# A change to a kernel

A Trainium2 kernel in Tile for eight cores. Each change is traced through the code before it is run; then its result is given, and at the end why.

## The inputs

From the reference program:

~~~python
D_MODEL = 1024
BATCH = 1
SEQ = 512
DEPTH = 2
N_HEADS = 16
N_KV_HEADS = 4
HEAD_DIM = 64
GROUP = N_HEADS // N_KV_HEADS
ATTN_WIDTH = N_HEADS * HEAD_DIM
KV_WIDTH = N_KV_HEADS * HEAD_DIM
WINDOW = 128
BLOCK = 128
ATTN_IN = 2 * ATTN_WIDTH + 2 * KV_WIDTH
POOL_WIDTH = D_MODEL
POOL_WINDOWS = (2, 4, 8, 16)
N_POOL_GROUPS = len(POOL_WINDOWS)
POOL_GC = POOL_WIDTH // N_POOL_GROUPS
POOL_IN = 2 * POOL_WIDTH
N_MIXERS = 2
N_A = (DEPTH + 1) // 2
N_B = DEPTH // 2
EPS = 1e-6
CHUNK = 64
Q_BLOCK = 128
ROPE_THETA = 10000.0
SB_HEAD_DIM = 64
SB_WIDTH = D_MODEL // 2
SB_HEADS = SB_WIDTH // SB_HEAD_DIM
DF_HEAD_DIM = 64
DF_WIDTH = D_MODEL - SB_WIDTH
DF_HEADS = DF_WIDTH // (2 * DF_HEAD_DIM)
MIX_WIDTH = SB_WIDTH + DF_WIDTH
PROJ_WIDTH = 3 * SB_WIDTH + 3 * DF_WIDTH
D_FF = 4 * D_MODEL
_drawn_inputs = setup_float32
def setup_float32(seed=0):
    out = dict(first_inputs(seed))
    for name, value in second_inputs(seed + 1).items():
        if name != "x":
            out[name + "_2"] = value
    return out
def setup_float32(seed=0):
    import zlib
    import numpy as np
    out = dict(_drawn_inputs(seed))
    spreads = {}
    factors = {'attn_sinks': 8.0,
     'attn_norm_2': 4.056,
     'subln_norm_2': 7.766,
     'lam_q2_2': 8.0,
     'mlp_norm_2': 3.682,
     'final_norm_2': 2.845}
    for name, (base, spread) in spreads.items():
        noise = np.random.default_rng([zlib.crc32(name.encode()), seed]).standard_normal(out[name].shape)
        drawn = base * np.exp(spread * noise) if base else spread * noise
        out[name] = __import__('jax').numpy.asarray(drawn.astype(out[name].dtype))
    for name, factor in factors.items():
        out[name] = (out[name] * factor).astype(out[name].dtype)
    return out
def setup_inputs():
    return {k: jnp.asarray(v).astype(jnp.bfloat16) for k, v in setup_float32(0).items()}
~~~

## The kernel

This version passes the check below.

~~~python
import math
import ml_dtypes
import numpy as np
import concourse.bass as bass
from concourse import mybir
BF = mybir.dt.bfloat16
F32 = mybir.dt.float32
F16 = mybir.dt.float16
A = mybir.ActivationFunctionType
O = mybir.AluOpType
AX = mybir.AxisListType
G8 = [list(range(8))]
NEG = -1.0e9
EPS = 1e-6
P = 128
T = 256
NCH = 2
bf16 = ml_dtypes.bfloat16
def input_shard_spec():
    R = ("core_a", "core_b", "hbm")
    return {
        "attn_w_out": (None, None, R),
        "attn_sinks": (None, R),
        "pool_w_out": (None, None, R),
        "pool_scale": (None, R),
        "final_g": (R,),
        "w_o_2": (None, None, R),
        "attn_norm_2": (None, R),
        "mlp_norm_2": (None, R),
        "w_ff1_2": (None, None, R),
        "w_ff2_2": (None, R, None),
        "final_norm_2": (R,),
    }
def _tables():
    k = np.arange(128)[:, None]
    q = np.arange(128)[None, :]
    t = {}
    t["ident"] = np.eye(128)
    m_prev_qk = np.where(k.T > q.T, 0.0, NEG)
    m_cur_qk = np.where(k.T <= q.T, 0.0, NEG)
    t["swa_qk"] = np.concatenate([m_prev_qk, m_cur_qk], 1)
    diag = np.where(k < q, 0.0, NEG)
    full = np.full((128, 128), NEG)
    zero = np.zeros((128, 128))
    t["sb_m"] = np.concatenate([diag, zero, full, diag], 1)
    t["ntri"] = np.where(k >= q, -1.0, 0.0)
    t["nones"] = -np.ones((128, 128))
    t["ones"] = np.ones((128, 128))
    rot = np.zeros((128, 128))
    for m in range(2):
        for f in range(64):
            if f < 32:
                rot[64 * m + f + 32, 64 * m + f] = -1.0
            else:
                rot[64 * m + f - 32, 64 * m + f] = 1.0
    t["rot"] = rot
    names = list(t)
    offs, o = {}, 0
    for n in names:
        offs[n] = (o, t[n].shape[1])
        o += t[n].shape[1]
    big = np.concatenate([t[n] for n in names], 1).astype(bf16)
    inv = 1.0 / (10000.0 ** (np.arange(0, 64, 2, dtype=np.float32) / 64))
    ang = np.arange(512, dtype=np.float32)[:, None] * inv[None, :]
    ang = np.concatenate([ang, ang], -1)
    cos = np.tile(np.cos(ang).T, (2, 1)).astype(np.float32)
    sin = np.tile(np.sin(ang).T, (2, 1)).astype(np.float32)
    kcs = np.stack([cos, sin], 1).astype(np.float16)
    qcs = np.zeros((2, 128, 2, 2, 128), np.float16)
    df_qk = np.zeros((2, 128, 2, 256), np.float32)
    for par in range(2):
        for c in range(2):
            s = c * 256 + par * 128
            qcs[par, :, c, 0] = cos[:, s:s + 128] * 0.125
            qcs[par, :, c, 1] = sin[:, s:s + 128] * 0.125
        qa = par * 128 + np.arange(128)
        ka = np.arange(256)
        ok = (ka[None, :] // 64) <= (qa[:, None] // 64)
        mm = np.where(ok, 0.0, NEG)
        df_qk[par, :, 0] = mm
    pool = np.zeros((4, 128, 3, 128), np.float32)
    for gi, w in enumerate((2, 4, 8, 16)):
        for qq in range(128):
            for j in range(w):
                if qq - j >= 0:
                    pool[gi, qq - j, 0, qq] += 1.0 / min(qq + 1, w)
                    pool[gi, qq - j, 1, qq] += 1.0 / w
                else:
                    pool[gi, 128 + qq - j, 2, qq] += 1.0 / w
            pool[gi, qq, 0, qq] -= 1.0
            pool[gi, qq, 1, qq] -= 1.0
    return big, offs, kcs, qcs, df_qk[:, :, 0].astype(bf16), pool.astype(np.float16)
def kernel(tc, ins, outs):
    nc = tc.nc
    out = outs[0]
    V, S, PE, GP, SY = nc.vector, nc.scalar, nc.tensor, nc.gpsimd, nc.sync
    big, offs, kcs_np, qcs_np, dfqk_np, pool_np = _tables()
    d_big = nc.inline_tensor(big, name="c_big")
    d_id16 = nc.inline_tensor(np.eye(128, dtype=np.float16), name="c_id16")
    d_kcs = nc.inline_tensor(kcs_np, name="c_kcs")
    d_qcs = nc.inline_tensor(qcs_np, name="c_qcs")
    d_dfqk = nc.inline_tensor(dfqk_np, name="c_dfqk")
    d_pool = nc.inline_tensor(pool_np, name="c_pool")
    pid = SY.partition_id()
    par = pid % 2
    hd = pid // 2
    vpar = V.partition_id() % 2
    from contextlib import ExitStack
    es = ExitStack()
    const = es.enter_context(tc.sbuf_pool(name="const", bufs=1))
    wp = es.enter_context(tc.sbuf_pool(name="wp", bufs=1))
    act = es.enter_context(tc.sbuf_pool(name="act", bufs=1))
    gat = es.enter_context(tc.sbuf_pool(name="gat", bufs=1))
    ps = es.enter_context(tc.psum_pool(name="ps", bufs=1))
    def PS(c, shape, dt=F32, name="ps"):
        return ps.tile(shape, dt, tag=f"p{c}", bufs=4, name=name)
    def W(c, shape, dt, name, tag=None, bufs=1):
        return act.tile(shape, dt, tag=f"{tag or name}_{c}", bufs=bufs, name=name)
    def G(c, shape, dt, name, tag=None, bufs=1):
        return gat.tile(shape, dt, tag=f"{tag or name}_{c}", bufs=bufs, name=name)
    class Bank:
        def __init__(self):
            self.first = None
        def mm(self, o, lhsT, rhs):
            i = PE.matmul(o, lhsT=lhsT, rhs=rhs, start=self.first is None, stop=True, skip_group_check=True)
            if self.first is None:
                self.first = i
            else:
                tc.add_manual_dep(
                    i.ins, self.first.ins.name,
                    mybir.DependencyInfo(mybir.DependencyClass.NoSync, mybir.DependencyReason.DATA),
                    reason="psum bank start",
                )
            return i
    S.preload_act_table_set("natural_log_exp_and_others")
    xt = wp.tile([P, 4, 1024], BF, tag="f2", bufs=2, name="xt")
    xv = ins["x"][0].rearrange("(b p) f -> p b f", p=P)
    cb = const.tile([P, big.shape[1]], BF, name="cb")
    g0b = const.tile([P, 8], BF, name="g0b")
    SY.dma_start(out=cb[:, 0:P], in_=d_big[:, 0:P])
    SY.dma_start(out=xt[:, 0, :], in_=xv[:, 0, :])
    g0r = const.tile([8, P], BF, name="g0r")
    SY.dma_start(out=g0r[:], in_=ins["norm_g"][0, :].rearrange("(k p) -> k p", p=P))
    SY.dma_start(out=xt[:, 1, :], in_=xv[:, 1, :])
    def C(n):
        o, w = offs[n]
        return cb[:, o:o + w]
    id16 = const.tile([P, P], F16, name="id16")
    ident = C("ident")
    ones = C("ones")
    w0 = wp.tile([P, 8, 384], BF, tag="f2", bufs=2, name="w0")
    w0v = ins["attn_w_in"][0].rearrange("(k p) c -> p k c", p=P)
    SY.dma_start(out=w0[:, :, 0:128], in_=w0v[:, :, bass.ds(pid * 128, 128)])
    SY.dma_start(out=w0[:, :, 128:192], in_=w0v[:, :, bass.ds(hd * 64 + 1024, 64)])
    SY.dma_start(out=w0[:, :, 192:256], in_=w0v[:, :, bass.ds(hd * 64 + 1280, 64)])
    SY.dma_start(out=w0[:, :, 256:384], in_=w0v[:, :, bass.ds(pid * 128 + 1536, 128)])
    SY.dma_start(out=xt[:, 2, :], in_=xv[:, 2, :])
    SY.dma_start(out=xt[:, 3, :], in_=xv[:, 3, :])
    SY.dma_start(out=cb[:, P:], in_=d_big[:, P:])
    SY.dma_start(out=id16[:], in_=d_id16[:, :])
    cols = const.tile([P, 16], BF, name="cols")
    def colload(j, ap1d):
        SY.dma_start(out=cols[:, j:j + 1], in_=ap1d.unsqueeze(1))
    sinkb = const.tile([P, 2], BF, name="sinkb")
    SY.dma_start(out=sinkb[:], in_=ins["attn_sinks"][0:1, :].to_broadcast([P, 2]))
    xob = wp.tile([P, 4, P], BF, name="xob")
    SY.dma_start(out=xob[:], in_=xv[:, :, bass.ds(pid * 128, 128)])
    colload(0, ins["norm_g"][1, bass.ds(pid * 128, 128)])
    colload(1, ins["final_g"][:])
    for j, n in ((2, "attn_norm_2"), (4, "mlp_norm_2"), (8, "subln_norm_2")):
        SY.dma_start(out=cols[:, j:j + 2], in_=ins[n].rearrange("l p -> p l"))
    colload(6, ins["final_norm_2"][:])
    colload(7, ins["pool_scale"][0, :])
    wu = wp.tile([P, 8, 256], BF, tag="f1", bufs=2, name="wu")
    wpv = ins["pool_w_in"][0].rearrange("(k p) c -> p k c", p=P)
    SY.dma_start(out=wu[:], in_=wpv[:, :, bass.ds(hd * 256, 256)])
    wmix = wp.tile([P, 2, P], BF, name="wmix")
    SY.dma_start(
        out=wmix[:],
        in_=ins["pool_w_mix"][0].rearrange("g (t p) d -> p (g t) d", p=P)[:, bass.ds(hd * 2, 2), bass.ds(par * 128, 128)],
    )
    wout0 = wp.tile([P, 8, P], BF, name="wout0")
    SY.dma_start(out=wout0[:], in_=ins["attn_w_out"][0].rearrange("(k p) c -> p k c", p=P))
    wz = wp.tile([P, 8, P], BF, name="wz")
    SY.dma_start(out=wz[:], in_=wpv[:, :, bass.ds(pid * 128 + 1024, 128)])
    bandm = const.tile([P, 3, P], F16, name="bandm")
    SY.dma_start(out=bandm[:], in_=d_pool[bass.ds(hd, 1)].rearrange("o p a q -> p (o a) q"))
    wout1 = wp.tile([P, 8, P], BF, name="wout1")
    SY.dma_start(out=wout1[:], in_=ins["pool_w_out"][0].rearrange("(k p) c -> p k c", p=P))
    kcs = const.tile([P, 2, 512], F16, name="kcs")
    qcs = const.tile([P, 2, 2, P], F16, name="qcs")
    dfqk = const.tile([P, 256], BF, name="dfqk")
    lamb = const.tile([P, 2, 4, 64], BF, name="lamb")
    def tables():
        SY.dma_start(out=kcs[:], in_=d_kcs[:, :, :])
        SY.dma_start(out=qcs[:], in_=d_qcs[bass.ds(par, 1)].rearrange("o p c a q -> p (o c) a q"))
        SY.dma_start(out=dfqk[:], in_=d_dfqk[bass.ds(par, 1)].rearrange("o p k -> p (o k)"))
        for i, n in enumerate(("lam_q1_2", "lam_k1_2", "lam_q2_2", "lam_k2_2")):
            SY.dma_start(out=lamb[:, :, i, :], in_=ins[n][0:2, :].unsqueeze(0).to_broadcast([P, 2, 64]))
    W2, WDF, WSB, F1, F2 = [], [], [], [], []
    chain = []
    def late(i):
        if len(chain) > 1:
            tc.add_manual_dep(
                i.ins, chain[-2].ins.name,
                mybir.DependencyInfo(mybir.DependencyClass.Sync, mybir.DependencyReason.DATA),
                reason="paced weight load",
            )
        chain.append(i)
    for l in range(2):
        w2 = wp.tile([P, 8, 576], BF, tag="w2", name=f"w2_{l}")
        wv = ins["w_in_2"][l].rearrange("(k p) c -> p k c", p=P)
        for dst, n, off in (
            (0, 64, pid * 64), (64, 64, pid * 64 + 512), (384, 64, pid * 64 + 1024),
            (256, 128, hd * 128 + 1536), (128, 128, hd * 128 + 2048), (448, 128, hd * 128 + 2560),
        ):
            late(SY.dma_start(out=w2[:, :, dst:dst + n], in_=wv[:, :, bass.ds(off, n)]))
        W2.append(w2)
        if l == 0:
            tables()
        wsb = wp.tile([P, 4, P], BF, tag="wsb", name=f"wsb_{l}")
        SY.dma_start(out=wsb[:], in_=ins["w_o_2"][l, 0:512, :].rearrange("(q g) c -> q g c", g=4))
        WSB.append(wsb)
        wdf = wp.tile([P, 4, P], BF, tag="wdf", name=f"wdf_{l}")
        late(SY.dma_start(out=wdf[:], in_=ins["w_o_2"][l, 512:1024, :].rearrange("(h p) c -> p h c", p=P)))
        WDF.append(wdf)
        f1 = wp.tile([P, 8, 512], BF, tag="f1", bufs=2, name=f"f1_{l}")
        f1v = ins["w_ff1_2"][l].rearrange("(k p) c -> p k c", p=P)
        for k in range(0, 8, 2):
            late(SY.dma_start(out=f1[:, k:k + 2, :], in_=f1v[:, k:k + 2, :]))
        F1.append(f1)
        f2 = wp.tile([P, 4, 1024], BF, tag="f2", bufs=2, name=f"f2_{l}")
        f2v = ins["w_ff2_2"][l].rearrange("(k p) c -> p k c", p=P)
        for k in range(4):
            late(SY.dma_start(out=f2[:, k, :], in_=f2v[:, k, :]))
        F2.append(f2)
    colf = const.tile([P, 16], F32, name="colf")
    V.tensor_copy(colf[:, 0:10], cols[:, 0:10])
    g_n1, g_f, g_fn, g_ps = colf[:, 0:1], colf[:, 1:2], colf[:, 6:7], colf[:, 7:8]
    g_an = [colf[:, 2:3], colf[:, 3:4]]
    g_mn = [colf[:, 4:5], colf[:, 5:6]]
    gfan = const.tile([P, 1], F32, name="gfan")
    V.tensor_tensor(gfan[:], g_f, g_an[0], O.mult)
    gsub = const.tile([P, 2], F32, name="gsub")
    linit = [0.8 - 0.6 * math.exp(-0.3 * l) for l in range(2)]
    for l in range(2):
        V.tensor_scalar(gsub[:, l:l + 1], colf[:, 8 + l:9 + l], 1.0 - linit[l], None, O.mult)
    eps = const.tile([P, 1], F32, name="eps")
    V.memset(eps[:], EPS)
    sinkf = const.tile([P, 2], F32, name="sinkf")
    V.tensor_copy(sinkf[:], sinkb[:])
    nsink = const.tile([P, 2], F32, name="nsink")
    V.tensor_scalar(nsink[:], sinkf[:], -1.0, None, O.mult)
    onesb = const.tile([8, P], BF, name="onesb")
    V.memset(onesb[:], 1.0)
    ones16 = const.tile([P, P], F16, name="ones16")
    V.memset(ones16[:], 1.0)
    lamv = const.tile([P, 2, 2], F32, name="lamv")
    ljunk = const.tile([P, 64], F32, name="ljunk")
    lame = const.tile([P, 2, 2], F32, name="lame")
    nlam = const.tile([P, 2], F32, name="nlam")
    def lam_setup():
        for l in range(2):
            for i in range(2):
                V.tensor_tensor_reduce(
                    ljunk[:], lamb[:, l, 2 * i, :], lamb[:, l, 2 * i + 1, :], op0=O.mult, op1=O.add,
                    scale=1.0, scalar=0.0, accum_out=lamv[:, l, i:i + 1],
                )
        S.activation(lame[:], lamv[:], A.Exp)
        for l in range(2):
            V.scalar_tensor_tensor(
                nlam[:, l:l + 1], lame[:, l, 1:2], -linit[l], lame[:, l, 0:1], O.add, O.subtract
            )
    turn = [0, 0]
    def stream(c):
        turn[c] ^= 1
        return f"m{c}{turn[c]}"
    def bcast(dst, src, strm, sizes=None, **how):
        with tc.collective(replica_groups=G8, shared_outs=[dst], sems=1, stream=strm) as cc:
            (recv,) = cc.sems
            inc = cc.remote_dma_broadcast_einops(dst, src, remote_sem=recv, sizes=sizes, **how)
            cc.wait_inc(recv, inc, acquire=[dst])
    def big_g(c, name, dt=F16):
        return G(c, [P, 8, T], dt, name, tag="hG", bufs=3)
    def ag(src, c, tag, dt=F16):
        g = big_g(c, f"{tag}G", dt)
        bcast(g[:], src, stream(c), repeat="R p f -> S p R f")
        return g
    def send_sums(c, rows):
        n = len(rows)
        pt = PS(c, [1, n, T], name="sums")
        bk = Bank()
        for i, src in enumerate(rows):
            sq = W(c, [P, T], BF, "sq", bufs=2)
            S.activation(sq[:], src, A.Square)
            bk.mm(pt[:, i, :], ones[:, 0:1], sq[:])
        sb = W(c, [1, n * T], BF, "srow", tag="srow" if n == 1 else "ho")
        V.tensor_copy(sb[:], pt[:].rearrange("o n t -> o (n t)"))
        g = G(c, [8, n * T], BF, "sG", tag="sG" if n == 1 else "sbG", bufs=2 if n == 1 else 1)
        bcast(g[:], sb[:], f"s{c}", repeat="R p f -> S (R p) f")
        return g
    def sum_ps(c, g, i):
        pt = PS(c, [P, T + 2], name="sumps")
        bk = Bank()
        bk.mm(pt[:, 0:T], onesb[:], g[:, i * T:(i + 1) * T])
        for b in range(2):
            bk.mm(pt[:, T + b:T + b + 1], g[:, i * T + b * P:i * T + (b + 1) * P], onesb[:, 0:1])
        return pt
    def ln_ms(c, pt, n=T + 2):
        l = W(c, [P, T + 2], F32, "lnms", bufs=2)
        S.activation(l[:, 0:n], pt[:, 0:n], A.Ln, scale=1.0 / 1024, bias=eps[:])
        return l
    def expn(c, l, k, n=T + 2):
        r = W(c, [P, T + 2], F32, "rr", bufs=2)
        S.activation(r[:, 0:n], l[:, 0:n], A.Exp, scale=-k)
        return r
    def sigmoid_of(c, zp, rB):
        z = W(c, [P, T], F32, "gz", tag="xfg")
        V.tensor_tensor(z[:], zp, rB, O.mult)
        zc = W(c, [P, T], F32, "gzc")
        V.tensor_scalar(zc[:], z[:], -40.0, None, O.max)
        S.activation(zc[:], zc[:], A.Exp, scale=-1.0)
        S.activation(zc[:], zc[:], A.Ln, bias=1.0)
        S.activation(zc[:], zc[:], A.Exp, scale=-1.0)
        gate = W(c, [P, T], F16, "gate", tag="t1")
        V.tensor_tensor(gate[:], z[:], zc[:], O.mult)
        return gate
    X = [None, None]
    hT, rd = [None, None], [None, None]
    g0t = PS(0, [P, 8], BF, name="g0t")
    PE.transpose(g0t[:], g0r[:], ident[0:8, 0:8])
    V.tensor_copy(g0b[:], g0t[:])
    def l0_prep(c):
        hT[c] = big_g(c, "hT")
        rd[c] = W(c, [P, 2, P], F16, "rd", tag="qn2")
        for b in range(2):
            B = 2 * c + b
            junk = W(c, [P, 1024], BF, "xjunk", tag="pD")
            S.activation(junk[:], xt[:, B, :], A.Square, accum_out=ss[:, B:B + 1])
            S.activation(r0[:, B:B + 1], ss[:, B:B + 1], A.Ln, scale=1.0 / 1024, bias=eps[:])
            S.activation(r0[:, B:B + 1], r0[:, B:B + 1], A.Exp, scale=-0.5)
            V.tensor_scalar(rd[c][:, b, :], ident, r0[:, B:B + 1], None, O.mult)
            pt = PS(c, [P, 8, P], BF, name="tr")
            for k in range(8):
                PE.transpose(pt[:, k, :], xt[:, B, k * P:(k + 1) * P], ident)
            sl = slice(b * P, (b + 1) * P)
            V.tensor_tensor(hT[c][:, :, sl], pt[:], g0b[:].unsqueeze(2).to_broadcast([P, 8, P]), O.mult)
    ss = const.tile([P, 4], F32, name="ss")
    r0 = const.tile([P, 4], F32, name="r0")
    kA = wp.tile([64, 512], F16, name="kA")
    vA = wp.tile([P, 4, 64], F16, name="vA")
    def l0_attn(c):
        pss = PS(c, [P, T], name="pss")
        PE.matmul(pss[:], lhsT=ones16[:], rhs=rd[c][:], start=True, stop=True)
        rB = W(c, [P, T + 2], F32, "rr", bufs=2)
        S.activation(rB[:, 0:T], pss[:], A.Copy)
        pa = PS(c, [P, 2, T], name="l0p")
        bk = Bank()
        for m in range(2):
            for k in range(8):
                bk.mm(pa[:, m, :], w0[:, k, m * P:(m + 1) * P], hT[c][:, k, :])
        qa = W(c, [64, 2, T], F16, "qa", tag="rlD")
        for h in range(2):
            hs = slice(h * 64, h * 64 + 64)
            V.scalar_tensor_tensor(qa[0:64, h, :], pa[hs, 0, :], 0.125, rB[hs, 0:T], O.mult, O.mult)
        V.tensor_tensor(kA[0:64, c * T:(c + 1) * T], pa[0:64, 1, :], rB[0:64, 0:T], O.mult)
        vT = W(c, [P, T], F16, "vT", tag="kn")
        V.tensor_tensor(vT[64:128, :], pa[64:128, 1, :], rB[64:128, 0:T], O.mult)
        pz = PS(c, [P, T], name="l0z")
        bk = Bank()
        for k in range(8):
            bk.mm(pz[:], w0[:, k, 256:384], hT[c][:, k, :])
        for b in range(2):
            pv = PS(c, [P, 64], F16, name="pv")
            PE.transpose(pv[:], vT[64:128, b * P:(b + 1) * P], id16[64:128, 64:128])
            S.activation(vA[:, 2 * c + b, :], pv[:], A.Copy)
        pn = [None, None]
        for b in range(2):
            B = 2 * c + b
            k0 = max(B - 1, 0) * P
            nk = (B + 1) * P - k0
            sc = PS(c, [P, 2, T], name="sc0")
            bk = Bank()
            bk.mm(sc[:, :, T - nk:T], ident, C("swa_qk")[:, T - nk:T].unsqueeze(1).to_broadcast([P, 2, nk]))
            for h in range(2):
                bk.mm(sc[:, h, T - nk:T], qa[0:64, h, b * P:(b + 1) * P], kA[0:64, k0:k0 + nk])
            mx = W(c, [P, 2], F32, f"mx{b}")
            V.tensor_reduce(mx[:], sc[:, :, T - nk:T], AX.X, O.max)
            nm = W(c, [P, 2], F32, f"nm{b}")
            V.scalar_tensor_tensor(nm[:], mx[:], -1.0, nsink[:], O.mult, O.min)
            es = W(c, [P, 2], F32, f"es{b}")
            V.tensor_tensor(es[:], nm[:], sinkf[:], O.add)
            S.activation(es[:], es[:], A.Exp)
            pr = W(c, [P, 2, T], F16, f"pr{b}", tag=("onD", "relu")[b])
            lsum = W(c, [P, 2], F32, f"ls{b}")
            for h in range(2):
                S.activation(
                    pr[:, h, T - nk:T], sc[:, h, T - nk:T], A.Exp, bias=nm[:, h:h + 1], accum_out=lsum[:, h:h + 1]
                )
            V.tensor_tensor(lsum[:], lsum[:], es[:], O.add)
            V.reciprocal(lsum[:], lsum[:])
            pn[b] = W(c, [P, 2, T], F16, f"pn{b}", tag=("yr", "bt")[b])
            for h in range(2):
                V.tensor_scalar(pn[b][:, h, T - nk:T], pr[:, h, T - nk:T], lsum[:, h:h + 1], None, O.mult)
        gate = sigmoid_of(c, pz[:], rB[:, 0:T])
        og = W(c, [P, T], F16, "og", tag="t2")
        for b in range(2):
            B = 2 * c + b
            kbs = [(0, B - 1), (1, B)] if B > 0 else [(1, B)]
            s0 = kbs[0][0]
            tp = PS(c, [P, 2, 2, P], F16, name="tp0")
            for s, kb in kbs:
                for h in range(2):
                    PE.transpose(tp[:, s, h, :], pn[b][:, h, s * P:(s + 1) * P], id16[:])
            pT = W(c, [P, 2, 2, P], F16, "pT0", tag="pT")
            S.activation(pT[:, s0:2], tp[:, s0:2], A.Copy)
            po = PS(c, [P, P], name="po0")
            for h in range(2):
                bk = Bank()
                for s, kb in kbs:
                    bk.mm(po[64 * h:64 * h + 64, :], vA[:, kb, :], pT[:, s, h, :])
            V.tensor_tensor(og[:, b * P:(b + 1) * P], po[:], gate[:, b * P:(b + 1) * P], O.mult)
        return ag(og[:], c, "oG")
    def new_x(c, y, gs, rows_extra=None, r2=None, rprev=None, dt=F16):
        xo = X[c]
        x = W(c, [P, T], F32, "x", bufs=2)
        xs = W(c, [P, T], dt, "xs", bufs=2)
        if rprev is not None:
            V.tensor_tensor(x[:], y, xo[:], O.add)
            V.scalar_tensor_tensor(xs[:], x[:], gs, rprev, O.mult, O.mult)
        else:
            xg = W(c, [P, T], F32, "xg")
            V.tensor_scalar(xg[:], xo[:], gs, None, O.mult)
            if r2 is not None:
                t = W(c, [P, T], F32, "yr")
                V.tensor_tensor(t[:], y, r2, O.mult)
                y = t[:]
            V.scalar_tensor_tensor(xs[:], y, gs, xg[:], O.mult, O.add)
        X[c] = x
        hg = ag(xs[:], c, "hG", dt)
        if rprev is None:
            V.tensor_tensor(x[:], y, xo[:], O.add)
        rows = [x[:]]
        if rows_extra is not None:
            x2 = W(c, [P, T], F32, "xfg")
            V.tensor_scalar(x2[:], x[:], rows_extra, None, O.mult)
            rows.append(x2[:])
        sg = send_sums(c, rows)
        return hg, sg
    def proj_out(c, w, g):
        py = PS(c, [P, T], name="py")
        bk = Bank()
        for k in range(8):
            bk.mm(py[:], w[:, k, :], g[:, k, :])
        return py
    wc = wp.tile([P, 8, P], F16, name="wc")
    def pool_setup():
        wuT = act.tile([P, 2, 8, P], BF, tag="f4k_1", bufs=1, name="wuT")
        for t in range(2):
            pt = PS(1, [P, 8, P], BF, name="wtr")
            for k in range(8):
                PE.transpose(pt[:, k, :], wu[:, k, t * P:(t + 1) * P], ident)
            S.activation(wuT[:, t], pt[:], A.Copy)
        for hlf in range(2):
            pt = PS(1, [P, 4, P], name="wcp")
            bk = Bank()
            for k in range(4):
                for t in range(2):
                    bk.mm(pt[:, k, :], wuT[:, t, hlf * 4 + k, :], wmix[:, t, :])
            S.activation(wc[:, hlf * 4:hlf * 4 + 4, :], pt[:], A.Copy)
    def own_x(c):
        pt = PS(c, [P, 2, P], BF, name="xtr")
        for b in range(2):
            PE.transpose(pt[:, b, :], xob[:, 2 * c + b, :], ident)
        X[c] = W(c, [P, T], F32, "x", bufs=2)
        S.activation(X[c][:], pt[:].rearrange("p b q -> p (b q)"), A.Copy)
    um = wp.tile([P, 4, P], F16, name="um")
    def l1_pool(c, hg, sg):
        pz = PS(c, [P, T], name="l1z")
        bk = Bank()
        for k in range(8):
            bk.mm(pz[:], wz[:, k, :], hg[:, k, :])
        pu = PS(c, [P, 2, P], name="pu")
        bk = Bank()
        for b in range(2):
            for k in range(8):
                bk.mm(pu[:, b, :], hg[:, k, b * P:(b + 1) * P], wc[:, k, :])
        lp = W(c, [P, T + 2], F32, "lp")
        S.activation(lp[:], sum_ps(c, sg, 0)[:], A.Ln, scale=1.0 / 1024, bias=eps[:])
        r = W(c, [P, T + 2], F32, "rp")
        S.activation(r[:], lp[:], A.Exp, scale=-0.5)
        gate = sigmoid_of(c, pz[:], r[:, 0:T])
        for b in range(2):
            V.tensor_scalar(um[:, 2 * c + b, :], pu[:, b, :], r[:, T + b:T + b + 1], None, O.mult)
        pp = PS(c, [P, 2, P], name="pp1")
        bk = Bank()
        for b in range(2):
            B = 2 * c + b
            bk.mm(pp[:, b, :], um[:, B, :], bandm[:, 0 if B == 0 else 1, :])
            if B > 0:
                bk.mm(pp[:, b, :], um[:, B - 1, :], bandm[:, 2, :])
        og = W(c, [P, T], F16, "og1", tag="t2")
        V.scalar_tensor_tensor(og[:], pp[:].rearrange("p b q -> p (b q)"), g_ps, gate[:], O.mult, O.mult)
        return ag(og[:], c, "oG"), lp, r
    kS = [wp.tile([64, 512], F16, name=f"kS{l}") for l in range(2)]
    kD = [wp.tile([P, 512], F16, name=f"kD{l}") for l in range(2)]
    vt = [wp.tile([P, 4, 192], F16, name=f"vt{l}") for l in range(2)]
    def l2_attn(l, c, hg, get_r):
        w2 = W2[l]
        nb = 2 * c + 2
        nh = nb // 2
        ho = W(c, [P, 8, P], F16, "ho")
        V.tensor_copy(ho[:], hg[:, :, bass.ds(vpar * 128, 128)])
        pa = PS(c, [P, 2, T], name="l2a")
        bk = Bank()
        for m in (1, 0):
            for k in range(8):
                bk.mm(pa[:, m, :], w2[:, k, m * P:(m + 1) * P], hg[:, k, :])
        pq = PS(c, [P, P], name="l2q")
        bk = Bank()
        for k in range(8):
            bk.mm(pq[:], w2[:, k, 256:384], ho[:, k, :])
        r = get_r()
        rB = r[:, 0:T]
        rq = W(c, [P, P], F32, "rq")
        V.tensor_copy(rq[:], r[:, bass.ds(vpar * 128, 128)])
        kn = W(c, [P, T], F16, "kn")
        V.tensor_tensor(kn[:], pa[:, 1, :], rB, O.mult)
        qn = W(c, [P, P], F16, "qn")
        V.tensor_tensor(qn[:], pq[:], rq[:], O.mult)
        qS = W(c, [64, T], F16, "qS")
        V.scalar_tensor_tensor(qS[:], pa[0:64, 0, :], 0.125, rB[0:64], O.mult, O.mult)
        V.tensor_tensor(kS[l][:, c * T:(c + 1) * T], pa[64:128, 0, :], rB[64:128], O.mult)
        pr = PS(c, [P, 3, P], name="l2r")
        bk = Bank()
        bk.mm(pr[:, 0:2, :], C("rot"), kn[:])
        bk.mm(pr[:, 2, :], C("rot"), qn[:])
        z = [None] * nh
        zb = [Bank() for _ in range(nh)]
        for hh in reversed(range(nh)):
            z[hh] = PS(c, [P, 2, T], name="zS")
            if hh == nh - 1:
                zb[hh].mm(z[hh][:], ident, C("sb_m"))
            for j in range(2):
                jj = 2 * hh + j
                zb[hh].mm(z[hh][:, j, :], kS[l][:, jj * P:(jj + 1) * P], qS[:])
        t1 = W(c, [P, T], F16, "t1")
        t2 = W(c, [P, T], F16, "t2")
        V.tensor_tensor(t1[:], kn[:], kcs[:, 0, c * T:(c + 1) * T], O.mult)
        V.tensor_tensor(t2[:], pr[:, 0:2, :].rearrange("p b q -> p (b q)"), kcs[:, 1, c * T:(c + 1) * T], O.mult)
        V.tensor_tensor(kD[l][:, c * T:(c + 1) * T], t1[:], t2[:], O.add)
        t3 = W(c, [P, P], F16, "t3")
        t4 = W(c, [P, P], F16, "t4")
        V.tensor_tensor(t3[:], qn[:], qcs[:, c, 0, :], O.mult)
        V.tensor_tensor(t4[:], pr[:, 2, :], qcs[:, c, 1, :], O.mult)
        qD = W(c, [P, P], F16, "qD")
        V.tensor_tensor(qD[:], t3[:], t4[:], O.add)
        nm = W(c, [P, 2], F32, "nmD")
        ls = W(c, [P, 2], F32, "lsD")
        scs = [PS(c, [P, nb * P], name="scD") for m in range(2)]
        pD = W(c, [P, 2, nb * P], F16, "pD")
        for m in range(2):
            hs = slice(64 * m, 64 * m + 64)
            bk = Bank()
            bk.mm(scs[m][:, (nb - 2) * P:nb * P], ident, dfqk[:])
            bk.mm(scs[m][:], qD[hs, :], kD[l][hs, 0:nb * P])
            V.tensor_reduce(nm[:, m:m + 1], scs[m][:], AX.X, O.max)
            V.tensor_scalar(nm[:, m:m + 1], nm[:, m:m + 1], -1.0, None, O.mult)
            S.activation(pD[:, m, :], scs[m][:], A.Exp, bias=nm[:, m:m + 1], accum_out=ls[:, m:m + 1])
        V.reciprocal(ls[:], ls[:])
        V.tensor_tensor(ls[:, 1:2], ls[:, 1:2], nlam[:, l:l + 1], O.mult)
        aD = W(c, [P, nb * P], F16, "aD")
        V.tensor_scalar(aD[:], pD[:, 0, :], ls[:, 0:1], None, O.mult)
        V.scalar_tensor_tensor(aD[:], pD[:, 1, :], ls[:, 1:2], aD[:], O.mult, O.add)
        pvv = PS(c, [P, 2, 192], name="l2v")
        bk = Bank()
        for b in range(2):
            for k in range(8):
                bk.mm(pvv[:, b, :], hg[:, k, b * P:(b + 1) * P], w2[:, k, 384:576])
        for b in range(2):
            S.activation(vt[l][:, 2 * c + b, :], pvv[:, b, :], A.Copy, scale=r[:, T + b:T + b + 1])
        e = W(c, [P, nb, T], F32, "eS", tag="f4k")
        sp = W(c, [P, nb, T], F16, "sp")
        wS = W(c, [P, nb, T], F16, "wS")
        for hh in reversed(range(nh)):
            sl = slice(2 * hh, 2 * hh + 2)
            V.tensor_scalar(e[:, sl, :], z[hh][:], 40.0, None, O.min)
            S.activation(e[:, sl, :], e[:, sl, :], A.Exp)
            S.activation(e[:, sl, :], e[:, sl, :], A.Ln, bias=1.0)
            V.scalar_tensor_tensor(sp[:, sl, :], z[hh][:], 60000.0, e[:, sl, :], O.min, O.max)
        for hh in reversed(range(nh)):
            for j in reversed(range(2 * hh, 2 * hh + 2)):
                for jj in reversed(range(j + 1, nb)):
                    zb[hh].mm(z[hh][:, j - 2 * hh, :], C("nones"), sp[:, jj, :])
                zb[hh].mm(z[hh][:, j - 2 * hh, :], C("ntri"), sp[:, j, :])
            S.activation(wS[:, 2 * hh:2 * hh + 2, :], z[hh][:], A.Exp)
        at = PS(c, [P, nb, P], F16, name="atD")
        for j in range(nb):
            PE.transpose(at[:, j, :], aD[:, j * P:(j + 1) * P], id16[:])
        aT = W(c, [P, nb, P], F16, "aT", tag="pT")
        S.activation(aT[:], at[:], A.Copy)
        D = PS(c, [P, P], name="polD")
        bk = Bank()
        for j in range(nb):
            bk.mm(D[:], vt[l][:, j, 64:192], aT[:, j, :])
        sq = W(c, [P, P], BF, "sqD")
        S.activation(sq[:], D[:], A.Square)
        pn = PS(c, [P, P], name="pnD")
        PE.matmul(pn[:], lhsT=ones, rhs=sq[:], start=True, stop=True)
        rs = W(c, [P, P], F32, "rsD")
        S.activation(rs[:], pn[:], A.Ln, scale=1.0 / 128, bias=eps[:])
        S.activation(rs[:], rs[:], A.Exp, scale=-0.5)
        do = W(c, [P, P], F16, "do")
        V.scalar_tensor_tensor(do[:], D[:], gsub[:, l:l + 1], rs[:], O.mult, O.mult)
        dG = G(c, [P, 8, P], F16, "dG")
        bcast(dG[:], do[:], stream(c), repeat="R p f -> S p R f")
        po = PS(c, [64, T], name="poS")
        bk = Bank()
        for j in reversed(range(nb)):
            bk.mm(po[:], vt[l][:, j, 0:64], wS[:, j, :])
        so = W(c, [64, T], F16, "so")
        V.tensor_copy(so[:], po[:])
        sbG = G(c, [P, 4, T], F16, "sbG")
        bcast(sbG[:], so[:], stream(c), sizes={"p": 16}, repeat="R (p g) f -> S (R p) g f")
        return sbG, dG
    def l2_out(l, c, sbG, dG):
        py = PS(c, [P, T], name="py2")
        bk = Bank()
        for h in range(4):
            bk.mm(py[:], WDF[l][:, h, :], dG[:, 2 * h:2 * h + 2, :])
        for g in range(4):
            bk.mm(py[:], WSB[l][:, g, :], sbG[:, g, :])
        return py
    def mlp(l, c, hg, sg):
        u = W(c, [P, 4, T], BF, "u", tag="k2a")
        for m2 in range(2):
            pa = PS(c, [P, 2, T], name="ff1")
            bk = Bank()
            for m in range(2):
                for k in range(8):
                    bk.mm(pa[:, m, :], F1[l][:, k, (2 * m2 + m) * P:(2 * m2 + m + 1) * P], hg[:, k, :])
            rr = W(c, [P, 2, T], F16, "relu")
            S.activation(rr[:], pa[:], A.Relu)
            V.tensor_tensor(u[:, 2 * m2:2 * m2 + 2, :], rr[:], rr[:], O.mult)
        r2 = expn(c, ln_ms(c, sum_ps(c, sg, 0)), 1.0)
        pay = W(c, [P, 8, T], BF, "pay", tag="f4k")
        for n2 in range(4):
            pb = PS(c, [P, 2, T], name="ff2")
            bk = Bank()
            for n in range(2):
                for k in range(4):
                    bk.mm(pb[:, n, :], F2[l][:, k, (2 * n2 + n) * P:(2 * n2 + n + 1) * P], u[:, k, :])
            if n2 % 2 == 0:
                S.activation(pay[:, 2 * n2:2 * n2 + 2, :], pb[:], A.Copy)
            else:
                V.tensor_copy(pay[:, 2 * n2:2 * n2 + 2, :], pb[:])
        parts = big_g(c, "red", BF)
        bcast(parts[:], pay[:], stream(c), rearrange="R p S f -> S p R f")
        return parts, r2
    def mlp_sum(c, parts):
        py = PS(c, [P, T], name="pysum")
        bk = Bank()
        for R in range(8):
            bk.mm(py[:], ident, parts[:, R, :])
        return py
    def final(c, hg, sg):
        pts = []
        for b in range(2):
            pt = PS(c, [P, 8, P], F16, name="ftr")
            for k in range(8):
                PE.transpose(pt[:, k, :], hg[:, k, b * P:(b + 1) * P], id16[:])
            pts.append(pt)
        r = expn(c, ln_ms(c, sum_ps(c, sg, 0)), 0.5)
        for b in range(2):
            ot = W(c, [P, 1024], BF, "ot", tag=("k2a", "pD")[b])
            col = r[:, T + b:T + b + 1]
            flat = pts[b][:].rearrange("p k f -> p (k f)")
            V.tensor_scalar(ot[:, 0:512], flat[:, 0:512], col, None, O.mult)
            S.activation(ot[:, 512:1024], flat[:, 512:1024], A.Copy, scale=col)
            s = c * T + b * P
            SY.dma_start(out=out[0, s:s + P, :], in_=ot[:])
    def r_first(c, sg, lp):
        la = ln_ms(c, sum_ps(c, sg, 0))
        e0 = expn(c, la, 1.0)
        rx = W(c, [P, T + 2], F32, "rx")
        S.activation(rx[:], la[:], A.Exp, scale=-0.5)
        t = W(c, [P, T + 2], F32, "bt")
        V.tensor_tensor(t[:], sum_ps(c, sg, 1)[:], e0[:], O.mult)
        lb = ln_ms(c, t)
        V.tensor_tensor(lb[:], lb[:], la[:], O.add)
        V.tensor_tensor(lb[:], lb[:], lp[:], O.subtract)
        r = expn(c, lb, 0.5)
        x3 = W(c, [P, T], F32, "x", bufs=2)
        V.scalar_tensor_tensor(x3[:], X[c][:], g_f, rx[:, 0:T], O.mult, O.mult)
        X[c] = x3
        return r
    l0_prep(0)
    l0_prep(1)
    og, st = [None, None], [None, None]
    for c in range(2):
        og[c] = l0_attn(c)
        own_x(c)
    pool_setup()
    for c in range(2):
        st[c] = new_x(c, proj_out(c, wout0, og[c])[:], g_n1, dt=BF)
    lam_setup()
    lps = [None, None]
    for c in range(2):
        o, lps[c], r = l1_pool(c, *st[c])
        st[c] = new_x(c, proj_out(c, wout1, o)[:], gfan[:], rows_extra=g_f, rprev=r[:, 0:T])
    for l in range(2):
        for c in range(2):
            hg, sg = st[c]
            if l == 0:
                gr = lambda: r_first(c, sg, lps[c])
            else:
                gr = lambda: expn(c, ln_ms(c, sum_ps(c, sg, 0)), 0.5)
            gg = l2_attn(l, c, hg, gr)
            st[c] = new_x(c, l2_out(l, c, *gg)[:], g_mn[l])
        nxt = g_an[1] if l == 0 else g_fn
        for c in range(2):
            parts, r2 = mlp(l, c, *st[c])
            st[c] = new_x(c, mlp_sum(c, parts)[:], nxt, r2=r2[:, 0:T])
    for c in range(2):
        final(c, *st[c])
    es.close()
~~~

## The check

Each version is built for the chip and then run in the instruction-level simulator with its race detector on. The run must end, and the outputs must be finite and agree with the reference within bounds. A version can fail by a data race, a semaphore race, a deadlock, NaN or inf, wrong values, a read of memory that it has not written, or a refusal by the build. The simulator fills memory that was never written with NaN and refuses most reads of bytes that still belong to an earlier tile. Tile gives a tile its slot at its first write; tiles of one tag take their slots in the order in which the code first writes them, while other ready work may be reordered; a deadlock over slots is found when the kernel is built.

## Change 1, to the kernel above

~~~diff
--- before.py
+++ after.py
@@ -40,9 +40,7 @@
     m_cur_qk = np.where(k.T <= q.T, 0.0, NEG)
     t["swa_qk"] = np.concatenate([m_prev_qk, m_cur_qk], 1)
     diag = np.where(k < q, 0.0, NEG)
-    full = np.full((128, 128), NEG)
-    zero = np.zeros((128, 128))
-    t["sb_m"] = np.concatenate([diag, zero, full, diag], 1)
+    t["sb_m"] = diag
     t["ntri"] = np.where(k >= q, -1.0, 0.0)
     t["nones"] = -np.ones((128, 128))
     t["ones"] = np.ones((128, 128))
@@ -142,6 +140,7 @@
     g0r = const.tile([8, P], BF, name="g0r")
     SY.dma_start(out=g0r[:], in_=ins["norm_g"][0, :].rearrange("(k p) -> k p", p=P))
     SY.dma_start(out=xt[:, 1, :], in_=xv[:, 1, :])
+    SY.dma_start(out=xt[:, 2, :], in_=xv[:, 2, :])
     def C(n):
         o, w = offs[n]
         return cb[:, o:o + w]
@@ -153,9 +152,8 @@
     SY.dma_start(out=w0[:, :, 0:128], in_=w0v[:, :, bass.ds(pid * 128, 128)])
     SY.dma_start(out=w0[:, :, 128:192], in_=w0v[:, :, bass.ds(hd * 64 + 1024, 64)])
     SY.dma_start(out=w0[:, :, 192:256], in_=w0v[:, :, bass.ds(hd * 64 + 1280, 64)])
+    SY.dma_start(out=xt[:, 3, :], in_=xv[:, 3, :])
     SY.dma_start(out=w0[:, :, 256:384], in_=w0v[:, :, bass.ds(pid * 128 + 1536, 128)])
-    SY.dma_start(out=xt[:, 2, :], in_=xv[:, 2, :])
-    SY.dma_start(out=xt[:, 3, :], in_=xv[:, 3, :])
     SY.dma_start(out=cb[:, P:], in_=d_big[:, P:])
     SY.dma_start(out=id16[:], in_=d_id16[:, :])
     cols = const.tile([P, 16], BF, name="cols")
@@ -247,6 +245,8 @@
         V.tensor_scalar(gsub[:, l:l + 1], colf[:, 8 + l:9 + l], 1.0 - linit[l], None, O.mult)
     eps = const.tile([P, 1], F32, name="eps")
     V.memset(eps[:], EPS)
+    eps2 = const.tile([P, 1], F32, name="eps2")
+    V.memset(eps2[:], EPS * EPS)
     sinkf = const.tile([P, 2], F32, name="sinkf")
     V.tensor_copy(sinkf[:], sinkb[:])
     nsink = const.tile([P, 2], F32, name="nsink")
@@ -430,7 +430,7 @@
             V.scalar_tensor_tensor(xs[:], x[:], gs, rprev, O.mult, O.mult)
         else:
             xg = W(c, [P, T], F32, "xg")
-            V.tensor_scalar(xg[:], xo[:], gs, None, O.mult)
+            GP.tensor_scalar(xg[:], xo[:], gs, None, O.mult)
             if r2 is not None:
                 t = W(c, [P, T], F32, "yr")
                 V.tensor_tensor(t[:], y, r2, O.mult)
@@ -537,21 +537,26 @@
         bk.mm(pr[:, 2, :], C("rot"), qn[:])
         z = [None] * nh
         zb = [Bank() for _ in range(nh)]
+        zw = [2 * T] * (nh - 1) + [T + P]
+        def zcol(j):
+            o = (j % 2) * T
+            return o, (P if j == nb - 1 else T)
         for hh in reversed(range(nh)):
-            z[hh] = PS(c, [P, 2, T], name="zS")
+            z[hh] = PS(c, [P, 2 * T], name="zS")
             if hh == nh - 1:
-                zb[hh].mm(z[hh][:], ident, C("sb_m"))
-            for j in range(2):
-                jj = 2 * hh + j
-                zb[hh].mm(z[hh][:, j, :], kS[l][:, jj * P:(jj + 1) * P], qS[:])
+                zb[hh].mm(z[hh][:, 0:P], ident, C("sb_m"))
+                zb[hh].mm(z[hh][:, T:T + P], ident, C("sb_m"))
+            for j in range(2 * hh, 2 * hh + 2):
+                o, n = zcol(j)
+                zb[hh].mm(z[hh][:, o:o + n], kS[l][:, j * P:(j + 1) * P], qS[:, T - n:T])
         t1 = W(c, [P, T], F16, "t1")
         t2 = W(c, [P, T], F16, "t2")
-        V.tensor_tensor(t1[:], kn[:], kcs[:, 0, c * T:(c + 1) * T], O.mult)
+        GP.tensor_tensor(t1[:], kn[:], kcs[:, 0, c * T:(c + 1) * T], O.mult)
         V.tensor_tensor(t2[:], pr[:, 0:2, :].rearrange("p b q -> p (b q)"), kcs[:, 1, c * T:(c + 1) * T], O.mult)
         V.tensor_tensor(kD[l][:, c * T:(c + 1) * T], t1[:], t2[:], O.add)
         t3 = W(c, [P, P], F16, "t3")
         t4 = W(c, [P, P], F16, "t4")
-        V.tensor_tensor(t3[:], qn[:], qcs[:, c, 0, :], O.mult)
+        GP.tensor_tensor(t3[:], qn[:], qcs[:, c, 0, :], O.mult)
         V.tensor_tensor(t4[:], pr[:, 2, :], qcs[:, c, 1, :], O.mult)
         qD = W(c, [P, P], F16, "qD")
         V.tensor_tensor(qD[:], t3[:], t4[:], O.add)
@@ -569,9 +574,9 @@
             S.activation(pD[:, m, :], scs[m][:], A.Exp, bias=nm[:, m:m + 1], accum_out=ls[:, m:m + 1])
         V.reciprocal(ls[:], ls[:])
         V.tensor_tensor(ls[:, 1:2], ls[:, 1:2], nlam[:, l:l + 1], O.mult)
-        aD = W(c, [P, nb * P], F16, "aD")
-        V.tensor_scalar(aD[:], pD[:, 0, :], ls[:, 0:1], None, O.mult)
-        V.scalar_tensor_tensor(aD[:], pD[:, 1, :], ls[:, 1:2], aD[:], O.mult, O.add)
+        dl = W(c, [P, 2, P], F16, "dl")
+        for m in range(2):
+            V.tensor_scalar(dl[:, m, :], id16[:], ls[:, m:m + 1], None, O.mult)
         pvv = PS(c, [P, 2, 192], name="l2v")
         bk = Bank()
         for b in range(2):
@@ -579,24 +584,28 @@
                 bk.mm(pvv[:, b, :], hg[:, k, b * P:(b + 1) * P], w2[:, k, 384:576])
         for b in range(2):
             S.activation(vt[l][:, 2 * c + b, :], pvv[:, b, :], A.Copy, scale=r[:, T + b:T + b + 1])
-        e = W(c, [P, nb, T], F32, "eS", tag="f4k")
-        sp = W(c, [P, nb, T], F16, "sp")
-        wS = W(c, [P, nb, T], F16, "wS")
+        e = W(c, [P, nh, 2 * T], F32, "eS", tag="f4k")
+        sp = W(c, [P, nh, 2 * T], BF, "sp")
+        wS = W(c, [P, nh, 2 * T], F16, "wS")
         for hh in reversed(range(nh)):
-            sl = slice(2 * hh, 2 * hh + 2)
-            V.tensor_scalar(e[:, sl, :], z[hh][:], 40.0, None, O.min)
-            S.activation(e[:, sl, :], e[:, sl, :], A.Exp)
-            S.activation(e[:, sl, :], e[:, sl, :], A.Ln, bias=1.0)
-            V.scalar_tensor_tensor(sp[:, sl, :], z[hh][:], 60000.0, e[:, sl, :], O.min, O.max)
+            n = zw[hh]
+            S.activation(e[:, hh, 0:n], z[hh][:, 0:n], A.Abs)
+            S.activation(e[:, hh, 0:n], e[:, hh, 0:n], A.Exp, scale=-1.0)
+            S.activation(e[:, hh, 0:n], e[:, hh, 0:n], A.Ln, bias=1.0)
+            V.scalar_tensor_tensor(sp[:, hh, 0:n], z[hh][:, 0:n], 0.0, e[:, hh, 0:n], O.max, O.add)
         for hh in reversed(range(nh)):
             for j in reversed(range(2 * hh, 2 * hh + 2)):
+                o, n = zcol(j)
                 for jj in reversed(range(j + 1, nb)):
-                    zb[hh].mm(z[hh][:, j - 2 * hh, :], C("nones"), sp[:, jj, :])
-                zb[hh].mm(z[hh][:, j - 2 * hh, :], C("ntri"), sp[:, j, :])
-            S.activation(wS[:, 2 * hh:2 * hh + 2, :], z[hh][:], A.Exp)
-        at = PS(c, [P, nb, P], F16, name="atD")
+                    oo, m = zcol(jj)
+                    zb[hh].mm(z[hh][:, o + n - m:o + n], C("nones"), sp[:, jj // 2, oo:oo + m])
+                zb[hh].mm(z[hh][:, o:o + n], C("ntri"), sp[:, hh, o:o + n])
+            S.activation(wS[:, hh, 0:zw[hh]], z[hh][:, 0:zw[hh]], A.Exp)
+        at = PS(c, [P, nb, P], name="atD")
+        bk = Bank()
         for j in range(nb):
-            PE.transpose(at[:, j, :], aD[:, j * P:(j + 1) * P], id16[:])
+            for m in range(2):
+                bk.mm(at[:, j, :], pD[:, m, j * P:(j + 1) * P], dl[:, m, :])
         aT = W(c, [P, nb, P], F16, "aT", tag="pT")
         S.activation(aT[:], at[:], A.Copy)
         D = PS(c, [P, P], name="polD")
@@ -616,8 +625,9 @@
         bcast(dG[:], do[:], stream(c), repeat="R p f -> S p R f")
         po = PS(c, [64, T], name="poS")
         bk = Bank()
-        for j in reversed(range(nb)):
-            bk.mm(po[:], vt[l][:, j, 0:64], wS[:, j, :])
+        for j in reversed(range(nb - 1)):
+            bk.mm(po[:], vt[l][:, j, 0:64], wS[:, j // 2, (j % 2) * T:(j % 2) * T + T])
+        bk.mm(po[:, P:T], vt[l][:, nb - 1, 0:64], wS[:, nh - 1, T:T + P])
         so = W(c, [64, T], F16, "so")
         V.tensor_copy(so[:], po[:])
         sbG = G(c, [P, 4, T], F16, "sbG")
@@ -680,18 +690,19 @@
             s = c * T + b * P
             SY.dma_start(out=out[0, s:s + P, :], in_=ot[:])
     def r_first(c, sg, lp):
-        la = ln_ms(c, sum_ps(c, sg, 0))
-        e0 = expn(c, la, 1.0)
-        rx = W(c, [P, T + 2], F32, "rx")
-        S.activation(rx[:], la[:], A.Exp, scale=-0.5)
+        s0 = sum_ps(c, sg, 0)
         t = W(c, [P, T + 2], F32, "bt")
-        V.tensor_tensor(t[:], sum_ps(c, sg, 1)[:], e0[:], O.mult)
-        lb = ln_ms(c, t)
-        V.tensor_tensor(lb[:], lb[:], la[:], O.add)
+        V.tensor_scalar(t[:], s0[:], EPS, None, O.mult)
+        V.tensor_tensor(t[:], sum_ps(c, sg, 1)[:], t[:], O.add)
+        lb = W(c, [P, T + 2], F32, "lnms", bufs=2)
+        S.activation(lb[:], t[:], A.Ln, scale=1.0 / 1024, bias=eps2[:])
         V.tensor_tensor(lb[:], lb[:], lp[:], O.subtract)
         r = expn(c, lb, 0.5)
+        rx = W(c, [P, T + 2], F32, "rx")
+        S.activation(rx[:, 0:T], s0[:, 0:T], A.Ln, scale=1.0 / 1024, bias=eps[:])
+        S.activation(rx[:, 0:T], rx[:, 0:T], A.Exp, scale=-0.5)
         x3 = W(c, [P, T], F32, "x", bufs=2)
-        V.scalar_tensor_tensor(x3[:], X[c][:], g_f, rx[:, 0:T], O.mult, O.mult)
+        GP.scalar_tensor_tensor(x3[:], X[c][:], g_f, rx[:, 0:T], O.mult, O.mult)
         X[c] = x3
         return r
     l0_prep(0)
~~~

### Trace

1. Hunks in order.
- `sb_m` shrinks from 512 to 128 columns; `big`, `cb` and `offs` follow.
- The `xt[:, 2]` and `xt[:, 3]` loads move earlier on the SY queue.
- `eps2` [P,1] F32, value 1e-12, is added.
- `xg`, `t1`, `t3` and `x3` move to `GP`.
- `z[hh]` becomes [P, 512]; `zw` and `zcol` are new. The last key block uses 128 columns.
- `aD` is replaced by `dl` [P,2,128] F16.
- `e`, `sp`, `wS` become [P, nh, 512]; `sp` turns BF; softplus uses Abs.
- `at` becomes F32 in PSUM, filled by matmuls.
- `po` takes the last block over columns 128:256 only.
- `r_first` uses one Ln for `r`, with `s0` kept longer.

2. Constants. `full` and `zero` fed only `sb_m`. `ident` is still the first name, so `cb[:, 0:P]` holds it, and `cb[:, P:]` loads the rest with `offs` recomputed from `t[n].shape[1]`. `C("sb_m")` has width 128, which both mask matmuls expect. Closed.

3. Load moves. Each `xt[:, B, :]` is still written once, before `l0_prep` reads it. `w0` and `xt` share tag `f2` with two slots; first-write order is still xt, w0, f2_0, f2_1. Closed.

4. Mask and scores, c=0: nb=2, nh=1, `zw=[384]`. The first matmul, `z[0][:, 0:128]`, has start and clears the bits of the bank. `z[0][:, 256:384]` then overwrites with diag. For j=0, `zcol` gives (0,256): columns 0:128 add to the mask, 128:256 find clear bits and overwrite. For j=1 it gives (256,128), with `qS[:, 128:256]` added to diag. The old second mask was `[full, diag]`; its `full` half is the 128 columns left out. Could a later matmul run before the start? The manual dependency in `Bank.mm` orders each behind `first`, and the Trainium skill's PSUM page says that MATMUL writes land in issue order. The two adds onto a region commute. For c=1, nh=2, `zw=[512,384]`: hh=1 behaves as above with j=2,3; hh=0 starts at 0:256 and then overwrites 256:512. No stale value enters the sums.

5. Are columns 384:512 of the last tile read? The reads of `z` and `e` are `z[hh][:, 0:n]`, `e[:, hh, 0:n]` and `z[hh][:, 0:zw[hh]]`, with n=384 at hh=nh-1; `sp` is read as `sp[:, jj // 2, oo:oo + m]` and `sp[:, hh, o:o + n]`, which end at column 384 there. `e` and `sp` are written over the same range. No unwritten byte is met.

6. Suffix sums, c=1. j=3: only `ntri` on 256:384 with `sp[:,1,256:384]`. j=2: jj=3 gives oo=256, m=128, destination 0+256-128=128:256, the second query half; then `ntri` on 0:256. j=1: jj=3 goes to 256+128=384:512, jj=2 (m=256) to 256:512. j=0: jj=3 to 128:256, jj=2 and jj=1 to 0:256. For the missing query half the old softplus was zero, so nothing is lost. In `po`, j=2,1,0 read `wS` at (1,0:256), (0,256:512), (0,0:256); the final matmul reads (1,256:384) into 128:256. For c=0 only j=0 precedes it, covering all 256 columns with start. Closed.

7. Softplus: max(z,0)+ln(1+exp(-|z|)). At z=-1e9, exp is 0, Ln is 0 and the sum is 0; large positive z cannot overflow. Is Abs in the loaded set? The Trainium skill's ScalarE page says that cheap functions, abs among them, are in every set. The vector op has one PSUM input, `z`, and one SBUF input, `e`. Its output is finite.

8. `sp` in BF16 has 8 significant bits against 11 in F16. The new weight exponent z-sp-suffix inherits that rounding: at z between 16 and 32 up to 0.0625, at z below 4 up to about 0.008. `attn_norm_2` is scaled by 4.056, so scores may be large. Does that break the bounds? A weight of a saturated key could be off by a few percent on individual keys, with random signs. A bf16 rounding of q and k in a reference of bf16 inputs disturbs scores by a comparable size, but neither the reference body nor the bound is printed. This remains an open risk of precision, not a shown failure.

9. `dl`. `id16` is loaded by `SY.dma_start(out=id16[:]...)`. `dl[:, m]` is diag(ls_m). `bk.mm(at[:, j, :], pD[:, m, jP:(j+1)P], dl[:, m, :])` gives out[k,q] = pD[q,m,k]·ls_m[q], summed over m. That is the transpose of the old `aD`. `ls[:,1]` already holds the factor `nlam`. `at` is 4·128·4 = 2048 bytes at nb=4, exactly one bank. The first matmul starts the bank, and other blocks find clear bits and overwrite, then m=1 adds. `aT` is F16 [P,nb,128], read as before. F16 rounding of `ls` costs 2^-11. Closed.

10. `r_first` algebra. Old: ln(S1·e0/1024+eps)+ln(S0/1024+eps), with e0 = 1/(S0/1024+eps), equals ln(S1/1024+eps·S0/1024+eps²). New: ln((S1+eps·S0)/1024+1e-12). The same. `eps2` is written by `V.memset` before use. `s0` has 258 written columns, all read by `t`. `rx` is written and read on 0:256 only. `V.tensor_tensor(t, sum_ps(...), t)` has a single PSUM input.

11. PSUM slots: tag `p{c}` has 4. At that point `pa`, `pq`, `s0` and the second sum are live: exactly four. Does any of them need a fifth to be released? `s0` is released by the `rx` Ln, which needs only `s0`, `eps` and the slot of `rx`. The second sum is released by `t`. `pa` and `pq` are released by `kn`, `qS`, `kS` and `qn` once `r` exists, and `r` needs only SBUF tiles after `t`. The next PSUM tile, `pr`, depends on them and comes after. No cycle.

12. `x` has two slots per chunk. `x3` is the tile after the one held in `X[c]`, and the older one had its last reader in `new_x`. `lnms` and `rr` now see fewer tiles. No cycle here either.

13. GP operands: `xo`, `gs`, `xg` are SBUF; `kn`, `kcs`, `t1` SBUF; `qn`, `qcs`, `t3` SBUF; `X[c]`, `g_f`, `rx`, `x3` SBUF. None is PSUM, as the Trainium skill demands of GpSimd. `t2` and `t4`, which read `pr`, stay on V. Each op is partition-local, so no core reads another's partitions, and Tile orders the V consumers. Is `scalar_tensor_tensor` accepted on GP? The Trainium skill does not say; a small build risk stays.

14. Space: `aD_1` of 1 KiB becomes `dl_1` of 512 bytes, `cb` loses 768 bytes, `eps2` is tiny. No growth of note.

15. Weighing. Indices, bits, slots and algebra all close. The riskiest new access is the partial z tile, closed by `zw[hh]` bounding every read and by `z[hh][:, T:T + P]` being masked after the bank start. What remains is the BF16 `sp` and the builder's acceptance of the GP form; neither shows a failure in printed lines. The forecast is a pass.

Verdict before the run: it passes the check (chance of passing: 77 in 100).

### Result

The version was refused by the build.

~~~text
ValueError: I-908: Engine Pool is invalid for TensorScalarPtr instruction. Must be DVE. A scalar_tensor_tensor runs only on the Vector engine (DVE), and the compiler refuses the program. Use nc.vector.scalar_tensor_tensor
~~~

## Why change 1 failed

Another version passed the same check. Against the failing version:

~~~diff
--- before.py
+++ after.py
@@ -245,6 +245,8 @@
         V.tensor_scalar(gsub[:, l:l + 1], colf[:, 8 + l:9 + l], 1.0 - linit[l], None, O.mult)
     eps = const.tile([P, 1], F32, name="eps")
     V.memset(eps[:], EPS)
+    c40 = const.tile([P, 1], F32, name="c40")
+    V.memset(c40[:], 40.0)
     eps2 = const.tile([P, 1], F32, name="eps2")
     V.memset(eps2[:], EPS * EPS)
     sinkf = const.tile([P, 2], F32, name="sinkf")
@@ -445,6 +447,7 @@
             x2 = W(c, [P, T], F32, "xfg")
             V.tensor_scalar(x2[:], x[:], rows_extra, None, O.mult)
             rows.append(x2[:])
+            X[c] = x2
         sg = send_sums(c, rows)
         return hg, sg
     def proj_out(c, w, g):
@@ -585,14 +588,14 @@
         for b in range(2):
             S.activation(vt[l][:, 2 * c + b, :], pvv[:, b, :], A.Copy, scale=r[:, T + b:T + b + 1])
         e = W(c, [P, nh, 2 * T], F32, "eS", tag="f4k")
-        sp = W(c, [P, nh, 2 * T], BF, "sp")
+        sp = W(c, [P, nh, 2 * T], F16, "sp")
         wS = W(c, [P, nh, 2 * T], F16, "wS")
         for hh in reversed(range(nh)):
             n = zw[hh]
-            S.activation(e[:, hh, 0:n], z[hh][:, 0:n], A.Abs)
-            S.activation(e[:, hh, 0:n], e[:, hh, 0:n], A.Exp, scale=-1.0)
+            S.activation(e[:, hh, 0:n], z[hh][:, 0:n], A.Relu, scale=-1.0, bias=c40[:])
+            S.activation(e[:, hh, 0:n], e[:, hh, 0:n], A.Exp, scale=-1.0, bias=c40[:])
             S.activation(e[:, hh, 0:n], e[:, hh, 0:n], A.Ln, bias=1.0)
-            V.scalar_tensor_tensor(sp[:, hh, 0:n], z[hh][:, 0:n], 0.0, e[:, hh, 0:n], O.max, O.add)
+            V.scalar_tensor_tensor(sp[:, hh, 0:n], z[hh][:, 0:n], 60000.0, e[:, hh, 0:n], O.min, O.max)
         for hh in reversed(range(nh)):
             for j in reversed(range(2 * hh, 2 * hh + 2)):
                 o, n = zcol(j)
@@ -702,7 +705,7 @@
         S.activation(rx[:, 0:T], s0[:, 0:T], A.Ln, scale=1.0 / 1024, bias=eps[:])
         S.activation(rx[:, 0:T], rx[:, 0:T], A.Exp, scale=-0.5)
         x3 = W(c, [P, T], F32, "x", bufs=2)
-        GP.scalar_tensor_tensor(x3[:], X[c][:], g_f, rx[:, 0:T], O.mult, O.mult)
+        GP.tensor_tensor(x3[:], X[c][:], rx[:, 0:T], O.mult)
         X[c] = x3
         return r
     l0_prep(0)
~~~

The message names the instruction: a `scalar_tensor_tensor` issued on the Pool engine, which the compiler accepts only on DVE. The change contains exactly one such call, in `r_first`:

`GP.scalar_tensor_tensor(x3[:], X[c][:], g_f, rx[:, 0:T], O.mult, O.mult)`

`GP` is `nc.gpsimd`. The kernel before the change wrote the same line with `V.`, and all its other `scalar_tensor_tensor` calls are also on `V`, which is what protected it. Operands do not matter: all are in SBUF, and the refusal is by engine and instruction kind. The rule comes from the message.

The repair replaces the call by `GP.tensor_tensor(x3[:], X[c][:], rx[:, 0:T], O.mult)`. That form has no scalar operand, so the factor `g_f` must come from elsewhere. `X[c] = x2` in `new_x` supplies it, since `x2` is `x` times `rows_extra`, and that call passes `rows_extra=g_f`. The product is still x · g_f · rx. This cures the fault, because the forbidden instruction is gone and the value is kept. The moved `GP.tensor_scalar` for `xg` and the `GP.tensor_tensor` calls for `t1` and `t3` stand in the passing version, so they were not refused.

On a chip. The build refuses this version, so no program exists and nothing reaches a chip.

The trace in hindsight. Step 13 reached the deciding line and asked the deciding question: "Is `scalar_tensor_tensor` accepted on GP?" It then answered "a small build risk stays" and went on. Operand memory had been tested there, the legality of the instruction on that engine had not. Step 15 then wrote that neither open point shows a failure and forecast a pass, so an open question was counted as nearly closed.

The printed code gave a warning: every `scalar_tensor_tensor` of the earlier kernel is on `V`, and this was the only one moved, among simpler `tensor_scalar` and `tensor_tensor` calls. The skill page on VectorE names `scalar_tensor_tensor` among that engine's instructions, but states no ban on Pool.

Step 8 left the BF16 `sp` as a precision risk. The passing version has `sp` in F16 and a clamped softplus, so it does not have that risk; whether BF16 alone would fail is not run. The recounts in steps 4, 6, 9, 10, 11 and 14 hold.

To carry over. When a change moves a call from `nc.vector` to `nc.gpsimd`, check that the instruction kind itself is allowed on Pool, apart from where its operands lie; `scalar_tensor_tensor` runs only on DVE.
